# A change to a kernel

A Trainium2 kernel in raw Bass. Each change is traced through the code before it is run; then its result is given, and at the end why.

## The inputs

From the reference program:

~~~python
D_MODEL = 1024
BATCH = 1
SEQ = 1024
DEPTH = 1
HEAD_DIM = 64
DIL_GROUPS = ((128, 1), (512, 4), (2048, 16))
N_DIL = len(DIL_GROUPS)
DIL_HEADS = 8
SWA_WINDOW = 128
SWA_Q_HEADS = 8
SWA_KV_HEADS = 2
SWA_GROUP = SWA_Q_HEADS // SWA_KV_HEADS
BLOCK = 128
ROPE_THETA = 10000.0
MEM_LEN = 256
X_HEADS = 4
X_HEAD_DIM = D_MODEL // X_HEADS
D_FF = 4 * D_MODEL
EPS = 1e-6
N_BRANCH = 2
DIL_WIDTH = N_DIL * DIL_HEADS * HEAD_DIM
DIL_OUT = DIL_HEADS * HEAD_DIM
SWA_Q_WIDTH = SWA_Q_HEADS * HEAD_DIM
SWA_KV_WIDTH = SWA_KV_HEADS * HEAD_DIM
GATE_WIDTH = N_BRANCH * D_MODEL
IN_WIDTH = 3 * DIL_WIDTH + SWA_Q_WIDTH + 2 * SWA_KV_WIDTH + GATE_WIDTH
kernel_name = "hybrid_dilated_swa_sink_gated_block"
_drawn_inputs = setup_inputs
def setup_inputs(seed: int = 0) -> dict:
    key = jax.random.key(seed)
    ks = jax.random.split(key, 20)
    f32 = jnp.float32
    def nrm(k, shape, fan_in):
        return jax.random.normal(k, shape, f32) * (fan_in ** -0.5)
    def gain(k, shape):
        return 1.0 + 0.01 * jax.random.normal(k, shape, f32)
    x = jax.random.normal(ks[0], (BATCH, SEQ, D_MODEL), f32)
    mem = jax.random.normal(ks[1], (BATCH, MEM_LEN, D_MODEL), f32)
    start = jax.random.randint(ks[2], (BATCH,), 0, 4096, dtype=jnp.int32)
    positions = start[:, None] + jnp.arange(SEQ, dtype=jnp.int32)[None, :]
    return {
        "x": x,
        "mem": mem,
        "positions": positions,
        "g_mix": gain(ks[3], (DEPTH, D_MODEL)),
        "w_in": nrm(ks[4], (DEPTH, D_MODEL, IN_WIDTH), D_MODEL),
        "b_gate": 0.01 * jax.random.normal(ks[5], (DEPTH, N_BRANCH, D_MODEL), f32),
        "sink": 0.5 * jax.random.normal(ks[6], (DEPTH, SWA_Q_HEADS), f32),
        "w_branch_a": nrm(ks[7], (DEPTH, DIL_OUT, D_MODEL), DIL_OUT),
        "w_branch_b": nrm(ks[8], (DEPTH, SWA_Q_WIDTH, D_MODEL), SWA_Q_WIDTH),
        "w_out": nrm(ks[9], (DEPTH, D_MODEL, D_MODEL), D_MODEL),
        "g_cross": gain(ks[10], (DEPTH, D_MODEL)),
        "g_mem": gain(ks[11], (DEPTH, D_MODEL)),
        "w_cq": nrm(ks[12], (DEPTH, D_MODEL, D_MODEL), D_MODEL),
        "w_ckv": nrm(ks[13], (DEPTH, D_MODEL, 2 * D_MODEL), D_MODEL),
        "w_co": nrm(ks[14], (DEPTH, D_MODEL, D_MODEL), D_MODEL),
        "g_mlp": gain(ks[15], (DEPTH, D_MODEL)),
        "w_1": nrm(ks[16], (DEPTH, D_MODEL, D_FF), D_MODEL),
        "w_2": nrm(ks[17], (DEPTH, D_FF, D_MODEL), D_FF),
        "g_final": gain(ks[18], (D_MODEL,)),
    }
def setup_inputs(seed=0):
    import zlib
    import numpy as np
    out = dict(_drawn_inputs(seed))
    spreads = {}
    factors = {'g_mix': 8.0,
     'b_gate': 8.0,
     'sink': 34.525,
     'g_cross': 8.0,
     'g_mem': 8.0,
     'g_mlp': 32.802,
     'g_final': 33.971}
    for name, (base, spread) in spreads.items():
        noise = np.random.default_rng([zlib.crc32(name.encode()), seed]).standard_normal(out[name].shape)
        drawn = base * np.exp(spread * noise) if base else spread * noise
        out[name] = __import__('jax').numpy.asarray(drawn.astype(out[name].dtype))
    for name, factor in factors.items():
        out[name] = (out[name] * factor).astype(out[name].dtype)
    return out
~~~

## The kernel

This version passes the check below. Parts that the changes do not touch are left out, as marked.

~~~python
from contextlib import ExitStack
import concourse.bass as bass
from concourse import mybir
F32 = mybir.dt.float32
F32R = mybir.dt.float32r
I32 = mybir.dt.int32
ACT = mybir.ActivationFunctionType
ALU = mybir.AluOpType
AX_X = mybir.AxisListType.X
P = 128
S = 1024
D = 1024
NT = S // P
KD = D // P
HALF = 512
HD = 64
DIL = (1, 4, 16)
PAIRS = 4
MEM = 256
# ... lines 20 to 33 left out
VW = HD + 1
# ... lines 35 to 39 left out
N_GATE = 42
N_OUT = N_GATE + 24
N_KV = N_OUT + 8
N_CQ = N_KV + 16
# ... lines 44 to 49 stand in the diff
F_AT = [("F0", 5, 1), ("F1", 6, 1)]
def wait_apart(engine, sem, value, passed):
    engine.wait_ge(sem, value)
    if not isinstance(value, int):
        engine.sem_inc(passed, 1)
class Step:
    def __init__(self, u, g, kinds, c=None, f=None, swa=None):
# ... lines 57 to 59 left out
        at = T_AT + V_AT * ("V" in kinds) + C_AT * (c is not None) + F_AT * (f is not None)
        self.turns = [x[0] for x in sorted(at, key=lambda x: (x[1], x[2]))]
        self.place = {x[0]: x[1:] for x in at}
        self.n = (u + 1) * 3 if "V" in kinds else 39 + (swa if swa is not None else 0)
    def at(self, slot, part):
# ... lines 65 to 77 left out
def hybrid_block(nc, x, mem, positions, g_mix, w_in, b_gate, sink, w_branch, w_out,
                 g_cross, g_mem, w_cq, w_ckv, w_co, g_mlp, w_1, w_2, g_final, rope_const, out):
    ctx = ExitStack()
    with ctx:
        def sb(stack, name, shape, dt=F32):
            return stack.enter_context(nc.sbuf_tensor(name, shape, dt))
        def sem(name):
            return ctx.enter_context(nc.semaphore(name))
        act_hi = sb(ctx, "act_hi", [P, KD, S], F32R)
        act_lo = sb(ctx, "act_lo", [P, KD, S], F32R)
        raw = sb(ctx, "raw", [P, 3, 1024])
# ... lines 89 to 104 left out
        ring_hi, ring_lo = new("ring_hi", 3, 1024, dt=F32R), new("ring_lo", 3, 1024, dt=F32R)
# ... lines 106 to 137 left out
        merged = new("merged", KD, S)
        new("pad_g1", MIDDLE - KD * S)
        ab_hi, ab_lo = new("ab_hi", 8, S, dt=F32R), new("ab_lo", 8, S, dt=F32R)
# ... lines 141 to 145 left out
        c_hi, c_lo = new("c_hi", 8, 1024, dt=F32R), new("c_lo", 8, 1024, dt=F32R)
        xb = new("xb", 2, D)
        resid.close()
        xt = [xa[:, t, :] for t in range(6)] + [xb[:, t, :] for t in range(2)]
        norms, new = layout()
        new("pad_n0", LOWER)
        mem_hi, mem_lo = new("mem_hi", KD, MEM, dt=F32R), new("mem_lo", KD, MEM, dt=F32R)
        xn2, gain_x, gain_m = new("xn2", 2, D), new("gain_x", D), new("gain_m", D)
# ... lines 154 to 156 left out
        OT = new("OT", KD, S)
# ... lines 158 to 161 left out
        qx = new("qx", 4, S)
        cross.close()
        mlp, new = layout()
        new("pad_m0", LOWER)
        hid_hi, hid_lo = new("hid_hi", 4, S, dt=F32R), new("hid_lo", 4, S, dt=F32R)
        new("pad_m1", MIDDLE - KD * S)
# ... lines 168 to 173 stand in the diff
                 scratch.rearrange("(m j r) g s -> m j r g s", j=8, r=2)]
        bank = [ctx.enter_context(nc.psum_tensor(f"bank{b}", [P, HALF], F32)) for b in range(8)]
        g_bank, s_bank, t_bank, o_bank = bank[0:2], bank[2:4], bank[4:6], bank[6:8]
# ... lines 177 to 182 stand in the diff
        rope_in, rope_sin, rope_tab = sem("rope_in"), sem("rope_sin"), sem("rope_tab")
        v_read, r_read, r_out = sem("v_read"), sem("r_read"), sem("r_out")
        vt_done, v_ready = sem("vt_done"), sem("v_ready")
        s_done, mx_done, neg_done, p_ready = sem("s_done"), sem("mx_done"), sem("neg_done"), sem("p_ready")
        t_unit, pt_ready, o_done, o_read = sem("t_unit"), sem("pt_ready"), sem("o_done"), sem("o_read")
        st_ready, ex_w, ex_r = sem("st_ready"), sem("ex_w"), sem("ex_r")
        o0_ready, o_scaled, tc_done, c_read = sem("o0_ready"), sem("o_scaled"), sem("tc_done"), sem("c_read")
        gd_ready, ge_ready = sem("gd_ready"), sem("ge_ready")
        kdup = sem("kdup")
        passed = [sem(f"passed{e}") for e in range(4)]
        tf_done, f_read, f_diff, f_exp, f_scaled = (sem(k) for k in ("tf_done", "f_read", "f_diff", "f_exp", "f_scaled"))
        dv = sem("dv")
        ab_h, ab_l, gates_done, y_done = (sem(k) for k in ("ab_h", "ab_l", "gates_done", "y_done"))
        g_sig, g_mul, mg_done = sem("g_sig"), sem("g_mul"), sem("mg_done")
        sp_hi, sp_lo, rg_done, rx_done = (sem(k) for k in ("sp_hi", "sp_lo", "rg_done", "rx_done"))
        xt_in, gx_in, gm_in, mem_in, gf_in = sem("xt_in"), sem("gx_in"), sem("gm_in"), sem("mem_in"), sem("gf_in")
        kv_done, kv_out, vxt_done, vx_out = (sem(k) for k in ("kv_done", "kv_out", "vxt_done", "vx_out"))
        qx_done, qx_out, xs_done, xm_done, xng_done = (sem(k) for k in ("qx_done", "qx_out", "xs_done", "xm_done", "xng_done"))
        xp_done, xr_done, xp_ready, xp_tr, xp_out, xo_done, xo_out = (
# ... lines 202 to 207 left out
        def col(w, c0, n=P):
            return w.rearrange("(k p) c -> p k c", p=P)[:, :, c0:c0 + n] if isinstance(c0, int) \
                else w.rearrange("(k p) c -> p k c", p=P)[:, :, bass.ds(c0, n)]
        @block.sync
        def _(sp_):
# ... lines 213 to 225 left out
            sp_.dma_start(rope_c[:, :], rope_const).then_inc(consts_in, 16)
            sp_.dma_start(sink8[:, :], sink.partition_broadcast(P)).then_inc(consts_in, 16)
            sp_.dma_start(bg[:, :], b_gate).then_inc(consts_in, 16)
            for t in range(4, NT):
                sp_.wait_ge(xn_done, t - 3)
                sp_.dma_start(AT[:, t % 4, :], xv[t]).then_inc(x_in[t % 4], 16)
# ... lines 232 to 234 left out
            with sp_.Fori(1, PAIRS) as hp:
                for g in G3:
                    for k, c0 in enumerate((V_OFF, K_OFF, 0)):
                        load(hp * 9 + 3 * g + k, k, col(wi, hp * P + (c0 + g * 512)))
            load(36, 0, col(wi, SV_OFF))
            load(37, 1, col(wi, SK_OFF))
            for hp in range(PAIRS):
                load(38 + hp, (38 + hp) % 3, col(wi, SQ_OFF + hp * P))
            with sp_.Fori(0, KD) as j:
                load(j * 3 + N_GATE, 0, col(wi, j * P + G_OFF))
# ... lines 245 to 260 stand in the diff
                    load2(i * 8 + (N_MLP + m), m % 2, col(w_1, i * FB + m * P))
                for m in range(4):
                    load2(i * 8 + (N_MLP + 4 + m), m % 2, w_2[bass.ds(i * FB + m * P, P), :])
            for t in range(NT):
                sp_.wait_ge(xn_done, 27 + t)
                sp_.dma_start(out[t * P:t * P + P, :], xt[t]).then_inc(out_done, 16)
            sp_.wait_ge(out_done, NT * 16)
        @block.gpsimd
        def _(pool):
# ... lines 270 to 286 left out
            def split(n, slot, turn, kind):
                pool.wait_ge(raw_in[slot], (turn + 1) * 16)
                if not (isinstance(n, int) and n < 3):
                    wait_apart(pool, half_done, (n - 2) * 2, passed[1])
                src, hi, lo = raw[:, slot, :], ring_hi[:, slot, :], ring_lo[:, slot, :]
# ... lines 292 to 297 left out
                for b in range(2):
                    pool.tensor_copy(part[1][b], part[0][b]).then_inc(w_hi, 1)
                pool.wait_ge(w_hi, (n + 1) * 2)
                for b in range(2):
                    pool.tensor_tensor(part[2][b], part[0][b], part[1][b].bitcast(F32), ALU.subtract)\
                        .then_inc(w_ready, 1)
            for k, kind in enumerate("VKQ"):
                split(k, k, 0, kind)
            with pool.Fori(1, 13) as u:
                for k, kind in enumerate("VKQ"):
# ... lines 308 to 350 stand in the diff
            if g == 1:
                return buf.rearrange("p (r b m) -> p b m r", r=4, b=2)[:, h]
            return buf.rearrange("p (r m) -> p m r", r=16)[:, 32 * h:32 * h + 32]
        def plain(buf, g):
            return buf if g == 0 else buf.rearrange("p (m r) -> p m r", r=DIL[g])
        def by_tokens(buf, g, h):
            if g == 0:
                return buf[:, HALF * h:HALF * h + HALF]
# ... lines 359 to 365 left out
        def _(act):
            def square(q, src):
                act.activation(xn[q % 2][:, :], src, ACT.Square, accum_out=ss[:, q % 8:q % 8 + 1]).then_inc(sq_done, 1)
# ... lines 369 to 468 left out
            for i in range(8):
                act.activation(ab_hi[:, i, :], AT[:, i, :] if i < 4 else BT[i - 4], ACT.Copy).then_inc(ab_h, 1)
            def gates(j):
                for half in range(2):
                    if not (isinstance(j, int) and j == 0):
                        act.wait_ge(mg_done, j * 2 + (half - 1))
                    for b in range(2):
                        wait_apart(act, gates_done, j * 4 + (2 * half + b + 1), passed[3])
                        bias = bg[:, KD * b + j:KD * b + j + 1] if isinstance(j, int) else bg[:, bass.ds(j + KD * b, 1)]
                        act.activation(sg[:, half, b, :], bank[4 * half + b][:, :], ACT.Sigmoid, bias=bias).then_inc(g_sig, 1)
            gates(0)
# ... lines 480 to 487 stand in the diff
                    else:
# ... lines 489 to 506 stand in the diff
            def norm_hi2(q, hi, t):
                for b in range(2):
                    act.wait_ge(nt_done, 2 * q + b + 1)
# ... lines 510 to 534 stand in the diff
                    act.wait_ge(vxt_done, a - 1)
                act.activation(spare[:, MEM * (a % 2):MEM * (a % 2) + MEM], bank[a % 4][:, 0:MEM], ACT.Copy).then_inc(kv_out, 1)
# ... lines 537 to 542 stand in the diff
                    if m >= 4 and half == 0:
                        act.wait_ge(xs_done, 4 * (m // 2 - 1))
                    act.activation(qx[:, m % 4, half * HALF:half * HALF + HALF], bank[(2 * m + half) % 4][:, :], ACT.Copy)\
                        .then_inc(qx_out, 1)
            XP = spare[:, 0:HALF].rearrange("p (t m) -> p t m", t=2)
# ... lines 548 to 554 left out
            def cross_out(v):
                act.wait_ge(xp_tr, v + 1)
                if v:
                    act.wait_ge(xo_done, v)
                act.activation(spare[:, HALF:2 * HALF], bank[6][:, :], ACT.Copy).then_inc(xp_out, 1)
            queries(0)
            queries(1)
            for v in range(16):
                cross_exp(v)
                if v:
                    cross_out(v - 1)
                if v % 4 == 1 and v < 12:
                    queries(v // 4 * 2 + 2)
# ... lines 568 to 574 stand in the diff
            def hidden(i):
                for m in range(4):
                    for half in range(2):
# ... lines 578 to 580 left out
                        act.activation(spare[:, half * HALF:half * HALF + HALF], bank[e % 4][:, :], ACT.Relu)\
                            .then_inc(relu_done, 1)
                        act.wait_ge(relu_done, i * 8 + (e + 1))
                        if e == 0:
                            act.wait_ge(rg_done, i * 16 + 32)
                        act.activation(hid_hi[:, m, half * HALF:half * HALF + HALF],
                                       spare[:, half * HALF:half * HALF + HALF], ACT.Square).then_inc(hsq_done, 1)
            with act.Fori(0, FF // FB) as i:
# ... lines 589 to 595 stand in the diff
                act.activation(raw[:, t % 2, :], xt[t], ACT.Square, accum_out=ss[:, t:t + 1]).then_inc(sq_done, 1)
                root(26 + t, t)
        @block.vector
        def _(dve):
            count = [0, 0]
            def chain(ins):
                ins.then_inc(dv, 1)
                count[0] += 1
                dve.wait_ge(dv, count[1] + count[0])
            gains = O1[:, :, :].rearrange("p a b -> p (a b)")[:, 0:D]
            def rsqrt(q, c=None):
                c = q % 8 if c is None else c
                c = slice(c, c + 1)
                if q:
                    dve.wait_ge(xn_done, q)
# ... lines 611 to 766 left out
            def cross_o(dve, v):
                h, pair = divmod(v, 4)
                dve.wait_ge(xo_done, v + 1)
                dve.tensor_copy(OT[:, 2 * h:2 * h + 2, pair * MEM:pair * MEM + MEM],
                                bank[7][:, :].rearrange("p (d c) -> p d c", d=2)).then_inc(xo_out, 1)
# ... lines 772 to 782 left out
            count[0], count[1] = before + DVE_CHAIN * (PAIRS - 1), 0
# ... lines 784 to 786 left out
            for h in range(2):
                window_rows(3, h, h)
            for i in range(8):
# ... lines 790 to 797 stand in the diff
                        dve.tensor_tensor(sg[:, half, b, :], sg[:, half, b, :], bank[4 * half + 2 + b][:, :], ALU.mult)\
                            .then_inc(g_mul, 1)
                    dve.wait_ge(g_mul, j * 4 + (2 * half + 2))
                    cols = slice(half * HALF, half * HALF + HALF)
                    dst = merged[:, j, cols] if isinstance(j, int) else merged[:, bass.ds(j, 1), cols]
                    a_, b_ = sg[:, half, 0, :], sg[:, half, 1, :]
                    if not isinstance(j, int):
                        a_, b_ = a_.unsqueeze(1), b_.unsqueeze(1)
                    dve.tensor_tensor(dst, a_, b_, ALU.add).then_inc(mg_done, 1)
            def split_lo(p, src, ks):
                for k in ks:
                    dve.wait_ge(sp_hi, 8 * p + k + 1)
                    dve.tensor_tensor(act_lo[:, k, :], src[:, k, :], act_hi[:, k, :].bitcast(F32), ALU.subtract)\
                        .then_inc(sp_lo, 1)
            dve.wait_ge(ab_l, 8)
# ... lines 813 to 820 stand in the diff
                                         op0=ALU.mult, op1=ALU.mult).then_inc(xn_done, 1)
            def norm_lo2(q, hi, lo, t):
                for b in range(2):
                    dve.wait_ge(hi_done, 2 * q + b + 1)
                    dst = (slice(None), slice(4 * b, 4 * b + 4), slice(t * P, t * P + P))
                    dve.tensor_tensor(lo[dst], bank[4 + (2 * q + b) % 4][:, :].rearrange("p (k c) -> p k c", k=4),
                                      hi[dst].bitcast(F32), ALU.subtract).then_inc(lo_done, 1)
            def add_x(count, r, b, t, nh):
                dve.wait_ge(rg_done, count + (r + 1))
# ... lines 830 to 855 stand in the diff
            for v in range(16):
                h, pair = divmod(v, 4)
                dve.wait_ge(xs_done, v + 1)
                if v >= 2:
                    dve.wait_ge(xp_done, 2 * (v - 1))
                dve.tensor_reduce(xm[:, v % 2, :], bank[4 + v % 2][:, :].rearrange("p (t m) -> p t m", t=2), AX_X,
# ... lines 862 to 882 left out
            def block_sums(i, last=False):
                for r in range(16):
                    t, nh = divmod(r, 2)
# ... lines 886 to 904 left out
        def _(pe):
            def product(dst, w_slot, c, k, half):
                cols = slice(half * HALF, half * HALF + HALF)
# ... lines 908 to 1039 left out
            def norm_turn(q):
                pe.wait_ge(xn_done, q + 1)
                for b in range(2):
                    if 2 * q + b >= 6:
                        pe.wait_ge(lo_done, 2 * q + b - 5)
                    for k in range(4):
                        mm = pe.transpose(bank[2 + (2 * q + b) % 6][:, k * P:k * P + P],
# ... lines 1047 to 1050 left out
            first = projection(0, 0, "V", 0)
# ... lines 1052 to 1071 left out
            def three(dst, wh, wl, ah, al, first, last, swap=False):
                for n, (w, a_) in enumerate(((wh, ah), (wh, al), (wl, ah))):
                    lhs, rhs = (a_, w) if swap else (w, a_)
                    mm = pe.matmul(dst, lhs, rhs, start=first and n == 0, stop=last and n == 2)
                return mm
            def gate(j, half, b):
                if half == 0:
                    pe.wait_ge(w_ready, (j * 3 + (N_GATE + b + 1)) * 2)
                if b == 0 and not (isinstance(j, int) and j == 0):
                    pe.wait_ge(mg_done, j * 2 + (half - 1))
                cols = slice(half * HALF, half * HALF + HALF)
                for k in range(KD):
                    ks = slice(k * P, k * P + P)
# ... lines 1085 to 1101 stand in the diff
                between()
                gate(j, 1, 0)
                gate(j, 1, 1)
                pe.wait_ge(w_ready, (j * 3 + (N_GATE + 3)) * 2)
                branches(j, 0)
                branches(j, 1)
            def last_window():
                for h in range(2):
# ... lines 1110 to 1126 stand in the diff
                    for k in range(KD):
                        if r == 0:
                            pe.wait_ge(sp_lo, 8 * p + k + 1)
# ... lines 1130 to 1152 stand in the diff
                               k == 0, k == KD - 1)
                mm.then_inc(kv_done, 1)
            def memory_rows(a):
                pe.wait_ge(kv_out, KD + a + 1)
                if a >= 4:
                    pe.wait_ge(vx_out, a - 3)
                else:
                    pe.wait_ge(lo_done, 36)
                for mt in range(2):
                    mm = pe.transpose(bank[4 + a % 4][:, mt * P:mt * P + P],
                                      spare[:, MEM * (a % 2) + mt * P:MEM * (a % 2) + mt * P + P], ident[:, :])
                mm.then_inc(vxt_done, 1)
# ... lines 1165 to 1171 stand in the diff
                    memory_rows(a - KD - 1)
            memory_rows(KD - 1)
            def queries(m):
                for half in range(2):
                    cols = slice(half * HALF, half * HALF + HALF)
                    for k in range(KD):
                        ks = slice(k * P, k * P + P)
                        wh, wl = c_hi[:, m % 4, ks], c_lo[:, m % 4, ks]
# ... lines 1180 to 1186 stand in the diff
                            if n == 2 and k == KD - 1:
                                mm.then_inc(qx_done, 1)
                            yield
            def cross_scores(v):
                h, pair = divmod(v, 4)
                if pair == 0:
# ... lines 1193 to 1195 left out
                for t in range(2):
                    for kk in range(2):
                        mm = pe.matmul(bank[4 + v % 2][:, t * MEM:t * MEM + MEM],
                                       qx[:, (2 * h + kk) % 4, (2 * pair + t) * P:(2 * pair + t + 1) * P],
                                       kx[:, 2 * h + kk, :], start=kk == 0, stop=kk == 1)
                mm.then_inc(xs_done, 1)
            XP = spare[:, 0:HALF].rearrange("p (t m) -> p t m", t=2)
            def cross_turn(v):
# ... lines 1204 to 1206 left out
                for mt in range(2):
                    for t in range(2):
                        mm = pe.transpose(bank[6][:, mt * MEM + t * P:mt * MEM + t * P + P],
                                          XP[:, t, mt * P:mt * P + P], ident[:, :])
                mm.then_inc(xp_tr, 1)
            def cross_weighted(v):
# ... lines 1213 to 1215 left out
                for dd in range(2):
                    for mt in range(2):
                        mm = pe.matmul(bank[7][:, dd * MEM:dd * MEM + MEM], vx[:, mt, (2 * h + dd) * P:(2 * h + dd + 1) * P],
# ... lines 1219 to 1235 left out
            residual(1)
            norm_turn2(25)
            def block_products(i):
                for m in range(4):
# ... lines 1240 to 1246 stand in the diff
                            pe.wait_ge(rx_done, 32)
                        cols = slice(half * HALF, half * HALF + HALF)
                        for k in range(KD):
                            ks = slice(k * P, k * P + P)
# ... lines 1251 to 1257 stand in the diff
                    for q in range(4):
                        if r == 0:
                            pe.wait_ge(sp_lo, i * 8 + (16 + 2 * q + 2))
                        mm = three(bank[4 + r % 4][:, :], c_hi[:, 4 + q, nh * HALF:nh * HALF + HALF],
                                   c_lo[:, 4 + q, nh * HALF:nh * HALF + HALF], hid_hi[:, q, t * P:t * P + P],
                                   hid_lo[:, q, t * P:t * P + P], q == 0, q == 3, swap=True)
                    mm.then_inc(rg_done, 1)
# ... lines 1265 to 1286 left out
~~~

## The check

Each version is built for the chip and then run in the instruction-level simulator with its race detector on. The run must end, and the outputs must be finite and agree with the reference within bounds. A version can fail by a data race, a semaphore race, a deadlock, NaN or inf, wrong values, a read of memory that it has not written, or a refusal by the build. The simulator fills memory that was never written with NaN and refuses most reads of bytes that still belong to an earlier tile.

## Change 1, to the kernel above

~~~diff
--- before.py
+++ after.py
@@ -44,6 +44,18 @@
 N_CO = N_CQ + 8
 N_MLP = N_CO + 8
 N_END = N_MLP + 64
+SIDE = (N_CQ - N_OUT) // 2
+RAW_KV = N_OUT // 3 + 3
+RAW_CQ = RAW_KV + 4
+def ready(n):
+    if isinstance(n, int) and N_OUT <= n < N_CQ:
+        n = N_OUT + (n - N_OUT) // 2
+    elif not isinstance(n, int) or n >= N_CQ:
+        n = n - SIDE
+    return (n + 1) * 2
+NORMS_OUT = [(0, 4, 5), (1, 5, 6), (2, 6, 7), (3, 7, 8), ("m0", 8, 9), (4, 9, 10), ("m1", 10, 11), (5, 11, 12),
+             (6, 13, 14), (7, 15, None)]
+NORMS_CO = [n for n in NORMS_OUT if n[0] not in ("m0", "m1")]
 T_AT = [(f"T{j - 1}", j, 0) for j in range(1, NT + 1)]
 V_AT = [("V0", 3, 1), ("V1", 4, 1)]
 C_AT = [("C0", 6, 1), ("C1", 7, 0), ("C2", 7, 1), ("C3", 8, 0), ("C4", 8, 1), ("C5", 8, 1)]
@@ -168,6 +180,7 @@
         gain_f = new("gain_f", D)
         mlp.close()
         spare = raw[:, 2, :]
+        kraw = [raw[:, 0, :], raw[:, 1, :], qx[:, 2, :], qx[:, 3, :]]
         scratch = nc.dram_tensor("scratch", (S, 3, 4), F32, kind="Internal").ap()
         g_sum = [scratch.rearrange("(j m) g s -> m j g s", m=P),
                  scratch.rearrange("(b m r) g s -> m r b g s", b=2, r=4),
@@ -177,6 +190,8 @@
         consts_in, x_in = sem("consts_in"), [sem(f"x_in{t}") for t in range(4)]
         raw_in = [sem(f"raw_in{s}") for s in range(3)]
         w_hi, w_ready, half_done = sem("w_hi"), sem("w_ready"), sem("half_done")
+        side_hi, side_ready, a_done = sem("side_hi"), sem("side_ready"), sem("a_done")
+        kraw_in = {s: sem(f"kraw_in{s}") for s in (2, 3)}
         made = sem("made")
         sq_done, rt_done, xn_done, nt_done = sem("sq_done"), sem("rt_done"), sem("xn_done"), sem("nt_done")
         hi_done, lo_done, var_done = sem("hi_done"), sem("lo_done"), sem("var_done")
@@ -245,16 +260,39 @@
                 load(j * 3 + (N_GATE + 1), 1, col(wi, j * P + (G_OFF + D)))
                 load(j * 3 + (N_GATE + 2), 2, col(w_branch, j * P))
             def load2(n, slot, src):
-                wait_apart(sp_, w_ready, (n - 1) * 2, passed[0])
+                wait_apart(sp_, w_ready, ready(n - 2), passed[0])
                 sp_.dma_start(raw[:, slot, :].rearrange("p (k c) -> p k c", k=src.shape[1]) if len(src.shape) == 3
                               else raw[:, slot, :], src).then_inc(raw_in[slot], 16)
             def columns(n0, w, tiles):
                 with sp_.Fori(0, tiles // 2) as j:
                     for k in range(2):
                         load2(j * 2 + (n0 + k), k, col(w, j * (2 * P) + k * P))
-            columns(N_OUT, w_out, KD)
-            columns(N_KV, w_ckv, 2 * KD)
-            columns(N_CQ, w_cq, KD)
+            for j in range(KD):
+                n = N_OUT + j
+                if j in (4, 6):
+                    sp_.wait_ge(side_ready, j // 2 - 1)
+                else:
+                    sp_.wait_ge(w_ready, ready(n - 3))
+                sp_.dma_start(raw[:, n % 3, :].rearrange("p (k c) -> p k c", k=KD), col(w_out, j * P)).then_inc(raw_in[n % 3], 16)
+            def load_kv(a, slot, column):
+                sp_.dma_start(kraw[slot].rearrange("p (k c) -> p k c", k=KD), col(w_ckv, column))\
+                    .then_inc(raw_in[slot] if slot < 2 else kraw_in[slot], 16)
+            for a in range(4):
+                sp_.wait_ge(*((w_ready, ready(N_KV - 2)), (side_ready, 4), (rg_done, 16), (rg_done, 16))[a])
+                load_kv(a, a, a * P)
+            with sp_.Fori(0, 3) as i:
+                for k in range(4):
+                    if k % 2 == 0:
+                        wait_apart(sp_, w_ready, i * 4 + (ready(N_KV) + k), passed[0])
+                    else:
+                        wait_apart(sp_, side_ready, i * 2 + (5 + k // 2), passed[0])
+                    load_kv(i * 4 + (4 + k), k, i * (4 * P) + (4 + k) * P)
+            for m in range(2):
+                sp_.wait_ge(*((w_ready, ready(N_CQ - 4)), (side_ready, SIDE - 1))[m])
+                sp_.dma_start(raw[:, m, :].rearrange("p (k c) -> p k c", k=KD), col(w_cq, m * P)).then_inc(raw_in[m], 16)
+            with sp_.Fori(1, KD // 2) as j:
+                for k in range(2):
+                    load2(j * 2 + (N_CQ + k), k, col(w_cq, j * (2 * P) + k * P))
             columns(N_CO, w_co, KD)
             with sp_.Fori(0, FF // FB) as i:
                 for m in range(4):
@@ -308,43 +346,47 @@
                     split(u * 3 + k, k, u, kind)
             for n in (39, 40, 41):
                 split(n, n % 3, n // 3, "Q")
-            def split_plain(n, raw_slot, turn, hi, lo, before, used):
-                pool.wait_ge(raw_in[raw_slot], (turn + 1) * 16)
+            def split_plain(count, filled, turn, src, hi, lo, before, used):
+                pool.wait_ge(filled, (turn + 1) * 16)
                 wait_apart(pool, before, used, passed[1])
-                src = raw[:, raw_slot, :]
                 for b in (slice(0, 512), slice(512, 1024)):
                     pool.tensor_copy(hi[:, b], src[:, b]).then_inc(w_hi, 1)
-                pool.wait_ge(w_hi, (n + 1) * 2)
+                pool.wait_ge(w_hi, count)
                 for b in (slice(0, 512), slice(512, 1024)):
                     pool.tensor_tensor(lo[:, b], src[:, b], hi[:, b].bitcast(F32), ALU.subtract).then_inc(w_ready, 1)
+            def split_gate(n, k, turn, before, used):
+                split_plain((n + 1) * 2, raw_in[k], turn, raw[:, k, :], ring_hi[:, k], ring_lo[:, k], before, used)
             for k in range(3):
-                split_plain(N_GATE + k, k, N_GATE // 3, ring_hi[:, k], ring_lo[:, k], half_done, 2 * (N_GATE + k - 2))
+                split_gate(N_GATE + k, k, N_GATE // 3, half_done, 2 * (N_GATE + k - 2))
             with pool.Fori(1, KD) as j:
                 for k in range(3):
                     before, used = ((gates_done, j * 4 - 1), (gates_done, j * 4), (y_done, j * 2))[k]
-                    split_plain(j * 3 + (N_GATE + k), k, j + N_GATE // 3, ring_hi[:, k], ring_lo[:, k], before, used)
-            def split_c(n, slot, before, used, pair=None):
-                turn = N_OUT // 3 + (n - N_OUT) // 2 if pair is None else pair
-                split_plain(n, slot % 2, turn, c_hi[:, slot], c_lo[:, slot], before, used)
-            def turns(n0, j):
-                return N_OUT // 3 + (n0 - N_OUT) // 2 + j // 2
+                    split_gate(j * 3 + (N_GATE + k), k, j + N_GATE // 3, before, used)
+            for j in range(0, KD, 2):
+                n = N_OUT + j
+                split_plain(ready(n), raw_in[n % 3], n // 3, raw[:, n % 3, :], c_hi[:, j], c_lo[:, j],
+                            *((a_done, 2) if j < 4 else (y_done, 16)))
+            def split_kv(a, slot, turn, before, used):
+                split_plain(a + ready(N_KV), raw_in[0] if slot == 0 else kraw_in[2], turn, kraw[slot],
+                            c_hi[:, slot], c_lo[:, slot], before, used)
+            for a in (0, 2):
+                split_kv(a, a, RAW_KV if a == 0 else 0, rg_done, 15)
+            with pool.Fori(0, 3) as i:
+                for k in (0, 2):
+                    split_kv(i * 4 + (4 + k), k, i + (RAW_KV + 1 if k == 0 else 1), kv_done, i * 4 + (k + 1))
+            def split_c(n, slot, before, used, turn=None):
+                turn = RAW_CQ + (n - N_CQ) // 2 if turn is None else turn
+                split_plain(ready(n), raw_in[slot % 2], turn, raw[:, slot % 2, :], c_hi[:, slot], c_lo[:, slot], before, used)
             for j in range(KD):
-                split_c(N_OUT + j, j, y_done, 16)
-            for j in range(4):
-                split_c(N_KV + j, j, rg_done, 15)
-            with pool.Fori(0, 4) as i:
-                for j in range(4):
-                    split_c(i * 4 + (N_KV + 4 + j), j, kv_done, i * 4 + (j + 1), i * 2 + turns(N_KV + 4, j))
-            for j in range(4):
-                split_c(N_CQ + 4 + j, j, qx_done, 2 * j + 2)
+                split_c(N_CQ + j, j % 4, *((kv_done, 13 + j) if j < 4 else (qx_done, 2 * (j - 3))))
             for j in range(KD):
-                split_c(N_CO + j, j, qx_done if j < 4 else xo_done, 2 * (j + 5) if j < 4 else 16)
+                split_c(N_CO + j, j, *((qx_done, 2 * (j + 5)) if j < 4 else (xo_done, 16)))
             for j in range(8):
                 split_c(N_MLP + j, j, rg_done, 31 if j < 4 else 32)
             with pool.Fori(1, FF // FB) as i:
                 for j in range(8):
                     split_c(i * 8 + (N_MLP + j), j, *((h_done, i * 8 + (2 * j - 6)) if j < 4 else (rg_done, i * 16 + 32)),
-                            i * 4 + turns(N_MLP, j))
+                            i * 4 + (RAW_CQ + (N_MLP + j - N_CQ) // 2))
         def ordered(buf, g, h):
             if g == 0:
                 return buf[:, HALF * h:HALF * h + HALF]
@@ -480,8 +522,18 @@
             with act.Fori(1, KD - 1) as j:
                 gates(j)
             gates(KD - 1)
-            def split_hi(p, src):
-                for k in range(KD):
+            def side_split(i, filled, turn, src, slot, before, used):
+                act.wait_ge(filled, (turn + 1) * 16)
+                act.wait_ge(before, used)
+                act.activation(c_hi[:, slot, :], src, ACT.Copy).then_inc(side_hi, 1)
+            def side_out(j):
+                n = N_OUT + j
+                side_split(j // 2, raw_in[n % 3], n // 3, raw[:, n % 3, :], j, *((a_done, 2) if j < 4 else (y_done, 16)))
+            def side_kv(a):
+                side_split(4 + a // 2, raw_in[1] if a % 4 == 1 else kraw_in[3], (RAW_KV if a % 4 == 1 else 0) + a // 4,
+                           kraw[a % 4], a % 4, *((kv_done, a - 3) if a >= 4 else (rg_done, 15)))
+            def split_hi(p, src, ks):
+                for k in ks:
                     if p == 0:
                         act.wait_ge(mg_done, 2 * k + 2)
                         act.wait_ge(gates_done, 32)
@@ -489,18 +541,23 @@
                         act.wait_ge(xo_out, 4 * (k // 2 + 1))
                         act.wait_ge(qx_done, 16)
                     act.activation(act_hi[:, k, :], src[:, k, :], ACT.Copy).then_inc(sp_hi, 1)
-            split_hi(0, merged)
+            split_hi(0, merged, range(KD - 1))
+            side_out(1)
+            side_out(3)
+            split_hi(0, merged, range(KD - 1, KD))
             act.wait_ge(y_done, 16)
             act.wait_ge(mg_done, 16)
             for t in range(NT):
                 act.dma_start(xt[t], x[t * P:t * P + P, :]).then_inc(xt_in, 16)
             act.wait_ge(sp_lo, 8)
+            act.dma_start(gain_x[:, :], g_cross.partition_broadcast(P)).then_inc(gx_in, 16)
             act.dma_start(gain_m[:, :], g_mem.partition_broadcast(P)).then_inc(gm_in, 16)
-            act.dma_start(gain_x[:, :], g_cross.partition_broadcast(P)).then_inc(gx_in, 16)
-            act.wait_ge(w_ready, 2 * N_OUT)
+            side_out(5)
+            side_out(7)
+            act.wait_ge(side_ready, 3)
             act.dma_start(spare, mem[0:P, :]).then_inc(mem_in, 16)
-            def norm_act(q, src, ready, count, hi, t):
-                act.wait_ge(ready, count)
+            def norm_act(q, src, ready_, count):
+                act.wait_ge(ready_, count)
                 act.wait_ge(nt_done, 2 * (q - 1))
                 act.activation(xn2[:, q % 2, :], src, ACT.Square, accum_out=ss[:, q % 8:q % 8 + 1]).then_inc(sq_done, 1)
                 root(q)
@@ -510,25 +567,30 @@
                     act.activation(hi[:, 4 * b:4 * b + 4, t * P:t * P + P],
                                    bank[4 + (2 * q + b) % 4][:, :].rearrange("p (k c) -> p k c", k=4),
                                    ACT.Copy).then_inc(hi_done, 1)
-            norm_act(8, spare, mem_in, 16, None, 0)
-            act.wait_ge(xn_done, 9)
-            act.dma_start(spare, mem[P:2 * P, :]).then_inc(mem_in, 16)
-            norm_act(9, spare, mem_in, 32, None, 0)
-            norm_hi2(8, mem_hi, 0)
             def norms(p):
-                q0 = 10 + 8 * p
-                for t in range(NT):
-                    norm_act(q0 + t, xt[t], rx_done, 16 * p + (t + 5 if t < 4 else 2 * t + 2), None, 0)
-                    if t:
-                        norm_hi2(q0 + t - 1, act_hi, t - 1)
-                    elif p == 0:
-                        norm_hi2(9, mem_hi, 1)
-                norm_hi2(q0 + 7, act_hi, 7)
+                last = None
+                for q, (t, r, _) in enumerate((NORMS_OUT, NORMS_CO)[p], 8 + 10 * p):
+                    if p == 0 and t == 7:
+                        side_kv(1)
+                        side_kv(3)
+                    if t in ("m0", "m1"):
+                        norm_act(q, spare, mem_in, 16 if t == "m0" else 32)
+                        if t == "m0":
+                            act.wait_ge(xn_done, q + 1)
+                            act.dma_start(spare, mem[P:2 * P, :]).then_inc(mem_in, 16)
+                    else:
+                        norm_act(q, xt[t], rx_done, 16 * p + r + 1)
+                    if last is not None:
+                        norm_hi2(q - 1, *last)
+                    last = (mem_hi, int(t[1])) if t in ("m0", "m1") else (act_hi, t)
+                norm_hi2(q, *last)
             norms(0)
             act.wait_ge(rg_done, 16)
             for a in range(KD):
                 act.wait_ge(kv_done, a + 1)
                 act.activation(kx[:, a, :], bank[a % 4][:, 0:MEM], ACT.Copy).then_inc(kv_out, 1)
+                if a % 2:
+                    side_kv(a + 4)
             for a in range(KD):
                 act.wait_ge(kv_done, KD + a + 1)
                 if a >= 2:
@@ -537,6 +599,8 @@
                 act.wait_ge(vxt_done, a + 1)
                 act.activation(vx[:, :, a * P:a * P + P], bank[4 + a % 4][:, 0:2 * P].rearrange("p (a d) -> p a d", a=2),
                                ACT.Copy).then_inc(vx_out, 1)
+                if a in (1, 3):
+                    side_kv(KD + a + 4)
             def queries(m):
                 for half in range(2):
                     act.wait_ge(qx_done, 2 * m + half + 1)
@@ -568,7 +632,7 @@
                 if v % 4 == 3 and v < 12:
                     queries(v // 4 * 2 + 3)
             cross_out(15)
-            split_hi(1, OT)
+            split_hi(1, OT, range(KD))
             act.wait_ge(sp_lo, 16)
             act.dma_start(gain_x[:, :], g_mlp.partition_broadcast(P)).then_inc(gx_in, 16)
             norms(1)
@@ -589,7 +653,7 @@
                 hidden(i)
             act.wait_ge(h_done, 64)
             act.dma_start(gain_f[:, :], g_final.partition_broadcast(P)).then_inc(gf_in, 16)
-            act.wait_ge(w_ready, 2 * N_END)
+            act.wait_ge(w_ready, ready(N_END - 1))
             for t in range(NT):
                 act.wait_ge(rx_done, 32 + 16 * 7 + 2 * t + 2)
                 act.wait_ge(xn_done, 26 + t)
@@ -790,8 +854,8 @@
                 dve.wait_ge(ab_h, i + 1)
                 dve.tensor_tensor(ab_lo[:, i, :], AT[:, i, :] if i < 4 else BT[i - 4], ab_hi[:, i, :].bitcast(F32),
                                   ALU.subtract).then_inc(ab_l, 1)
-            def merge(j):
-                for half in range(2):
+            def merge(j, halves=(0, 1)):
+                for half in halves:
                     dve.wait_ge(y_done, j * 2 + (half + 1))
                     for b in range(2):
                         dve.wait_ge(g_sig, j * 4 + (2 * half + b + 1))
@@ -813,8 +877,20 @@
             merge(0)
             with dve.Fori(1, KD - 1) as j:
                 merge(j)
-            merge(KD - 1)
-            split_lo(0, merged, range(KD))
+            def side_lo(i, src, slot):
+                dve.wait_ge(side_hi, i + 1)
+                dve.tensor_tensor(c_lo[:, slot, :], src, c_hi[:, slot, :].bitcast(F32), ALU.subtract).then_inc(side_ready, 1)
+            def side_out(j):
+                side_lo(j // 2, raw[:, (N_OUT + j) % 3, :], j)
+            def side_kv(a):
+                side_lo(4 + a // 2, kraw[a % 4], a % 4)
+            split_lo(0, merged, range(4))
+            merge(KD - 1, (0,))
+            split_lo(0, merged, range(4, KD - 1))
+            merge(KD - 1, (1,))
+            side_out(1)
+            side_out(3)
+            split_lo(0, merged, range(KD - 1, KD))
             def normed(q, src, gain):
                 rsqrt(q)
                 dve.scalar_tensor_tensor(out=xn2[:, q % 2, :], in0=src, scalar=rs[:, q % 8:q % 8 + 1], in1=gain,
@@ -830,26 +906,38 @@
                 c = slice(nh * HALF, nh * HALF + HALF)
                 dve.tensor_tensor(xt[t][:, c], xt[t][:, c], bank[b][:, :], ALU.add).then_inc(rx_done, 1)
             def residual(p):
-                q0 = 10 + 8 * p
+                norms_, q0 = (NORMS_OUT, NORMS_CO)[p], 8 + 10 * p
                 dve.wait_ge(gx_in, 16 * (p + 1))
                 for r, (t, nh) in enumerate(RESIDUAL):
+                    if p == 0 and r in (0, 2):
+                        side_out(5 + r)
+                    if p == 0 and r == 15:
+                        side_kv(1)
+                        side_kv(3)
                     if p:
                         dve.wait_ge(rx_done, 16 * p + r)
                     add_x(16 * p, r, r % 4, t, nh)
-                    if p == 0 and r == 1:
-                        dve.wait_ge(gm_in, 16)
-                        normed(8, spare, gain_m[:, :])
-                    if p == 0 and r == 3:
-                        normed(9, spare, gain_m[:, :])
-                        norm_lo2(8, mem_hi, mem_lo, 0)
-                    if nh:
-                        dve.wait_ge(rx_done, 16 * p + r + 1)
-                        normed(q0 + t, xt[t], gain_x[:, :])
-                        if t:
-                            norm_lo2(q0 + t - 1, act_hi, act_lo, t - 1)
-                        elif p == 0:
-                            norm_lo2(9, mem_hi, mem_lo, 1)
-                norm_lo2(q0 + 7, act_hi, act_lo, 7)
+                    for i, (what, at, _) in enumerate(norms_):
+                        if at == r:
+                            if what in ("m0", "m1"):
+                                dve.wait_ge(gm_in, 16)
+                                normed(q0 + i, spare, gain_m[:, :])
+                            else:
+                                dve.wait_ge(rx_done, 16 * p + r + 1)
+                                normed(q0 + i, xt[what], gain_x[:, :])
+                            if i:
+                                last_lo(norms_[i - 1][0], q0 + i - 1)
+                if p == 0:
+                    last_lo(7, 17)
+                    for a in range(5, 2 * KD, 2):
+                        side_kv(a)
+                else:
+                    last_lo(7, 25)
+            def last_lo(what, q):
+                if what in ("m0", "m1"):
+                    norm_lo2(q, mem_hi, mem_lo, int(what[1]))
+                else:
+                    norm_lo2(q, act_hi, act_lo, what)
             dve.wait_ge(xt_in, NT * 16)
             residual(0)
             XP = spare[:, 0:HALF].rearrange("p (t m) -> p t m", t=2)
@@ -1085,17 +1173,20 @@
                     mm = three(bank[4 * half + b][:, :], ring_hi[:, b, ks], ring_lo[:, b, ks],
                                act_hi[:, k, cols], act_lo[:, k, cols], k == 0, k == KD - 1)
                 mm.then_inc(gates_done, 1)
+            def branch(half, b, first=False):
+                cols = slice(half * HALF, half * HALF + HALF)
+                for k in range(4):
+                    n = 4 * b + k
+                    if first:
+                        pe.wait_ge(ab_l, n + 1)
+                    ks = slice(n * P, n * P + P)
+                    mm = three(bank[4 * half + 2 + b][:, :], ring_hi[:, 2, ks], ring_lo[:, 2, ks],
+                               ab_hi[:, n, cols], ab_lo[:, n, cols], k == 0, k == 3)
+                return mm
             def branches(j, half):
-                cols = slice(half * HALF, half * HALF + HALF)
-                for b in range(2):
-                    for k in range(4):
-                        n = 4 * b + k
-                        if isinstance(j, int) and j == 0 and half == 0:
-                            pe.wait_ge(ab_l, n + 1)
-                        ks = slice(n * P, n * P + P)
-                        mm = three(bank[4 * half + 2 + b][:, :], ring_hi[:, 2, ks], ring_lo[:, 2, ks],
-                                   ab_hi[:, n, cols], ab_lo[:, n, cols], k == 0, k == 3)
-                mm.then_inc(y_done, 1)
+                first = isinstance(j, int) and j == 0 and half == 0
+                branch(half, 0, first)
+                branch(half, 1, first).then_inc(y_done, 1)
             def gate_tile(j, between=lambda: None):
                 gate(j, 0, 0)
                 gate(j, 0, 1)
@@ -1110,17 +1201,26 @@
                     window_turn(3, h, t_bank[h])
                 pe.wait_ge(f_read, 8)
             gate_tile(0, last_window)
-            with pe.Fori(1, KD) as j:
+            with pe.Fori(1, KD - 1) as j:
                 gate_tile(j)
+            for half in range(2):
+                for b in range(2):
+                    gate(KD - 1, half, b)
+            pe.wait_ge(w_ready, N_OUT * 2)
+            for b in range(2):
+                for half in range(2):
+                    branch(half, b).then_inc(y_done if b else a_done, 1)
             def wide(ring, k, nh):
                 return ring[:, 4 * nh:4 * nh + 4, k * P:k * P + P]
             def residual(p):
-                q0 = 10 + 8 * p
+                norms_, q0 = (NORMS_OUT, NORMS_CO)[p], 8 + 10 * p
                 for r, (t, nh) in enumerate(RESIDUAL):
                     if r == 0:
                         pe.wait_ge(mg_done, 16) if p == 0 else pe.wait_ge(qx_out, 16)
                     if r in (0, 4):
-                        pe.wait_ge(w_ready, 2 * ((N_OUT, N_CO)[p] + 4 * nh + 4))
+                        pe.wait_ge(w_ready, ready((N_OUT + 2, N_CO + 3)[p] + 4 * nh))
+                        if p == 0:
+                            pe.wait_ge(side_ready, 2 * nh + 2)
                     if r >= 4:
                         pe.wait_ge(rx_done, 16 * p + r - 3)
                     rows = slice(t * P, t * P + P)
@@ -1130,23 +1230,25 @@
                         mm = three(bank[r % 4][:, :].rearrange("p (s c) -> p s c", s=4), wide(c_hi, k, nh), wide(c_lo, k, nh),
                                    act_hi[:, k, rows], act_lo[:, k, rows], k == 0, k == KD - 1, swap=True)
                     mm.then_inc(rg_done, 1)
-                    if p == 0 and r in (2, 4):
-                        norm_turn2(8 + (r == 4))
-                    if r in (5, 6, 7, 8, 10, 12, 14):
-                        norm_turn2(q0 + {5: 0, 6: 1, 7: 2, 8: 3, 10: 4, 12: 5, 14: 6}[r])
+                    for i, (_, _, at) in enumerate(norms_):
+                        if at == r:
+                            norm_turn2(q0 + i)
             def norm_turn2(q):
                 pe.wait_ge(xn_done, q + 1)
                 for b in range(2):
-                    pe.wait_ge(lo_done, 2 * q + b - 3 if q > 9 else 2 * 8)
+                    pe.wait_ge(lo_done, max(2 * q + b - 3, 2 * 8))
                     for k in range(4):
                         mm = pe.transpose(bank[4 + (2 * q + b) % 4][:, k * P:k * P + P],
                                           xn2[:, q % 2, (4 * b + k) * P:(4 * b + k + 1) * P], ident[:, :])
                     mm.then_inc(nt_done, 1)
             residual(0)
             pe.wait_ge(rx_done, 16)
-            pe.wait_ge(lo_done, 20)
-            def memory_tile(n, m):
-                pe.wait_ge(w_ready, (n + 1) * 2)
+            pe.wait_ge(lo_done, 30)
+            def memory_tile(a, m):
+                if a % 2:
+                    pe.wait_ge(side_ready, 4 + a // 2 + 1)
+                else:
+                    pe.wait_ge(w_ready, ready(N_KV + a))
                 for k in range(KD):
                     ks = slice(k * P, k * P + P)
                     mm = three(bank[m][:, 0:MEM], c_hi[:, m, ks], c_lo[:, m, ks], mem_hi[:, k, :], mem_lo[:, k, :],
@@ -1165,7 +1267,7 @@
             for a in range(2 * KD):
                 if a >= 4:
                     pe.wait_ge(kv_out, a - 3)
-                memory_tile(N_KV + a, a % 4)
+                memory_tile(a, a % 4)
                 if a == 1:
                     norm_turn2(17)
                 if a > KD:
@@ -1180,7 +1282,7 @@
                         for n, (w, a_) in enumerate(((wh, act_hi), (wh, act_lo), (wl, act_hi))):
                             if n == 0 and k == 0:
                                 if half == 0:
-                                    pe.wait_ge(w_ready, 2 * (N_CQ + m + 1))
+                                    pe.wait_ge(w_ready, ready(N_CQ + m))
                                 pe.wait_ge(*((qx_out, 2 * m + half - 3) if m >= 2 else (kv_out, 16)))
                             mm = pe.matmul(bank[(2 * m + half) % 4][:, :], w, a_[:, k, cols],
                                            start=n == 0 and k == 0, stop=n == 2 and k == KD - 1)
@@ -1240,7 +1342,7 @@
                     for half in range(2):
                         e = 2 * m + half
                         if half == 0:
-                            pe.wait_ge(w_ready, i * 16 + 2 * (N_MLP + m + 1))
+                            pe.wait_ge(w_ready, i * 16 + ready(N_MLP + m))
                         pe.wait_ge(sp_lo, i * 8 + (16 + e - 3))
                         if m == 0:
                             pe.wait_ge(lo_done, 52 if half else 44)
@@ -1251,7 +1353,7 @@
                             mm = three(bank[e % 4][:, :], c_hi[:, m, ks], c_lo[:, m, ks], act_hi[:, k, cols],
                                        act_lo[:, k, cols], k == 0, k == KD - 1)
                         mm.then_inc(h_done, 1)
-                pe.wait_ge(w_ready, i * 16 + 2 * (N_MLP + 8))
+                pe.wait_ge(w_ready, i * 16 + ready(N_MLP + 7))
                 for r in range(16):
                     t, nh = divmod(r, 2)
                     pe.wait_ge(rx_done, i * 16 + (32 + r - 3))
~~~

### Trace

1. Hunks, in diff order.
 - Constants: `SIDE`=12, `RAW_KV`=25, `RAW_CQ`=29, `ready(n)`, and the norm tables.
 - Buffers and semaphores: `kraw` over `raw` slots 0 and 1 and `qx` 2 and 3; `side_hi`, `side_ready`, `a_done`, `kraw_in`.
 - Sync: new loads for w_out, w_ckv and w_cq.
 - GpSimd: splits only even w_out and w_ckv tiles.
 - ScalarE: `side_split` writes the hi part of odd tiles, and `norms` is reordered.
 - VectorE: `side_lo` writes their lo part, and the last merge is halved.
 - TensorE: the last gate tile is reordered, with changed waits in residual, memory and query products.

2. Values of `ready`. Gate tile 65 gives 132. Tiles 66/67 give 134, 68/69 give 136, 72/73 give 140, 74 gives 142, 86 gives 154, 89 gives 156, 90 gives 158 and 169 gives 316. GpSimd adds 2 per even tile in 66..89, so tile 66 brings 134 and memory tile a brings `a + ready(N_KV)`=142+a. `w_hi` counts alike. The register form `n - SIDE` is used only for n ≥ 90 (`load2` first passes 92-2=90). All agree.

3. w_out raw slots. Tiles 66..73 use n%3 = 0,1,2,0,1,2,0,1, at turns 22,22,22,23,23,23,24,24. Does each load wait for the old occupant's reader?
 - j=0,1,2: 128, 130, 132, which are tiles 63, 64, 65.
 - j=3: 134, the reader of tile 66.
 - j=4, slot 1, occupant j=1: `side_ready` 1.
 - j=5: ready(68)=136.
 - j=6, occupant j=3: `side_ready` 2.
 - j=7, occupant j=4: 138.
 Each matches, and slots 0 and 1 then stand at turn 25 = `RAW_KV`.

4. w_ckv loads. a=0 waits 140 (tile 72), and a=1 waits `side_ready` 4 (tile 73). Loop i=0: a=4 waits 142, a=5 waits side 5, a=6 waits 144, a=7 waits side 6. Last trip i=2: 150, 9, 152, 10, the readers of a=8..11. Then w_cq m=0 waits 154 (a=12) and m=1 waits side 11 (a=13). Four fills per slot bring turn 29 = `RAW_CQ`. No fill overtakes a wait on the same semaphore, since each load follows the previous reader's finish.

5. `kraw[2]` and `kraw[3]` lie on `qx`, whose layout is partly in left-out lines. The loads wait `rg_done` 16, after every residual(0) product. If `qx` covers upper `c` slots, that wait closes it. Their last readers are GpSimd a=14 and VectorE a=15; TensorE waits for both before those tiles, and queries(2), which writes qx[2], follows `qx_done`. That end is ordered. Whether `qx` could touch `xn2`, live until norm_turn2(17), is not printed. The `norms` buffers after LOWER total 32 KiB, as OT does, and `gain_x` is reloaded only once OT has been split (`sp_lo` 16), which suggests that OT, not `qx`, shares those bytes.

6. Last gate tile. TensorE runs gates (7,0,0),(7,0,1),(7,1,0),(7,1,1), waits 132, then branch halves 0,1 for b=0 (`a_done` 1,2) and 0,1 for b=1 (`y_done` 15,16). Could `y_done` 15 release half 0 too early? Banks 2 and 3 are both complete, because matmuls complete in program order. Their previous contents were read by `mg_done` 13, which the gates waited for.

7. The writing of c slots 0..3 now starts after `a_done` 2 rather than `y_done` 16. Still read then are ab_hi and ab_lo 4..7. Both pairs are [8, S] beside [8, 1024] of equal dtype, so safety needs equal starts. The `resid` pads are left out; `pad_g1` puts ab after MIDDLE, and nothing printed contradicts equality.

8. VectorE and ScalarE around this. ScalarE does hi 0..6 (`mg_done` up to 14, `gates_done` 32), side_out(1), side_out(3), then hi 7 (`mg_done` 16). VectorE does lo 0..3, merge half 0, lo 4..6, merge half 1, side lo 1 and 3, then lo 7. Neither `mg_done` 16 nor the side splits wait on each other, so there is no cycle. `act_lo` is overwritten after `sp_hi`, hence after all gates.

9. Start of residual(0). `gain_x` is issued before side_out(5), so VectorE's `gx_in` wait is met; then side_out(5) at r=0 and 7 at r=2. TensorE waits 136 and side 2 at r=0, 140 and side 4 at r=4. The mem load into `spare` waits `side_ready` 3, which is tile 71, slot 2's last occupant.

10. Norm sequence q=8..17: x0..x3, m0, x4, m1, x5, x6, x7. At r=8, ScalarE squares m0 (q=12) and waits `xn_done` 13 before reloading `spare`. VectorE gives 13 and only then waits for hi of q=11, so nothing blocks. norm_act(12) needs `nt_done` 22, turned after r=7. m1 (q=14) needs 26, turned after r=9. norm_turn2(14) waits `lo_done` 25 and 26, which are q=12's and guard the same banks. The second pass starts at q=18 and ends at 25, keeping the final 26.

11. Possible deadlock at r=15: VectorE waits for side_kv(3), ScalarE waits `kraw_in[3]`, and sync waits `rg_done` 16. TensorE's r=15 needs `rx_done` 12 and norm_turn2(16), which needs `xn_done` 17 from r=13 and `lo_done` 30. norm_hi2(15), feeding q=15's lo, precedes side_kv on ScalarE. So TensorE reaches 16 and the chain resolves.

12. Memory products. `lo_done` 30 is q=14, the second mem tile. Tile 1 needs side 5, then norm_turn2(17) releases norm_hi2(17) and VectorE's last lo. ScalarE side_kv(5) follows kx 1 and waits `kv_done` 2; 7, 9 and 11 follow with 4, 6 and 8. The second loop's a=0 needs tile 9, already split. side_kv(13) after a=1 needs 10, and a=3 needs memory_rows(3) after tile 12, even and waiting `kv_done` 9. side_kv(15) needs 12. There is no cycle, and `side_hi` reaches 12 in VectorE's order.

13. Later tiles. GpSimd w_cq j=0..3 wait `kv_done` 13..16, and j=4..7 wait `qx_done` 2..8. w_co and MLP turns continue from 29 in twos. The new ScalarE copies and VectorE subtracts use SBUF f32/f32r operands, like existing ones. lo is formed from the stored hi, so rounding is covered.

14. Weighing. No count fails, and the orderings close by hand. The riskiest new access is the DMA into `qx` slots 2 and 3 at `rg_done` 16, closed on its printed side by that wait; next is `a_done` 2 for c slots 0..3. Both rest partly on left-out layout. The forecast is that the version should pass.

Verdict before the run: it passes the check (chance of passing: 83 in 100).

### Result

The version passed the check.

## Why change 1 passed

A near version failed with a data race:

~~~text
RaceCondition: Single-core race (core 0)
WRITE(c_hi) without proper synchronization with prior op READ(ab_hi) which is PE instruction #4490, but this WRITE is only synchronized with PE instructions through #4484.
Prior Instruction I-8552 :  PE Matmult out=[dt.float32@bank6_set:[[512, 128], [1, 512]]] in=[dt.float32r@ab_hi_set+1536:[[8192, 128], [1, 512]], dt.float32r@ring_lo_set+2176:[[3072, 128], [1, 128]]] start_tensor_calc=False stop_tensor_calc=False tile_size=(128, 128) tile_position=(0, 0) 
[cut]
~~~

From that version to this one:

~~~diff
--- before.py
+++ after.py
@@ -366,5 +366,5 @@
                 n = N_OUT + j
                 split_plain(ready(n), raw_in[n % 3], n // 3, raw[:, n % 3, :], c_hi[:, j], c_lo[:, j],
-                            *((a_done, 1) if j < 4 else (y_done, 16)))
+                            *((a_done, 2) if j < 4 else (y_done, 16)))
             def split_kv(a, slot, turn, before, used):
                 split_plain(a + ready(N_KV), raw_in[0] if slot == 0 else kraw_in[2], turn, kraw[slot],
@@ -529,5 +529,5 @@
             def side_out(j):
                 n = N_OUT + j
-                side_split(j // 2, raw_in[n % 3], n // 3, raw[:, n % 3, :], j, *((a_done, 1) if j < 4 else (y_done, 16)))
+                side_split(j // 2, raw_in[n % 3], n // 3, raw[:, n % 3, :], j, *((a_done, 2) if j < 4 else (y_done, 16)))
             def side_kv(a):
                 side_split(4 + a // 2, raw_in[1] if a % 4 == 1 else kraw_in[3], (RAW_KV if a % 4 == 1 else 0) + a // 4,
~~~

The easiest place to break was the early reuse of `c_hi` and `c_lo` slots 0 to 3. The change starts to fill them once the b = 0 branches end, instead of after `y_done` 16.

TensorE runs `for b in range(2):` outside `for half in range(2):`, so `a_done` 1 covers only half 0 of b = 0. Half 1 still reads slots 0 to 3 of `ab_hi` and `ab_lo`. The line `*((a_done, 2) if j < 4 else (y_done, 16))`, on GpSimd and in ScalarE's `side_out`, waits for both halves. The increment rides on a matmul, and the Trainium skill's TensorE page says matmuls complete in program order, so `a_done` 2 covers every b = 0 read.

The near version waited for `a_done` 1. Its message names a read into bank6 (`4 * half + 2 + b` with half 1, b 0), `ab_hi` offset 1536 (slot 1, columns from 512) and `ring_lo` offset 2176 (slot 2, block 1). Synchronisation reached #4484. Six matmuls on, #4490 is the third product of k = 1 in that half, if #4484 carries the increment. The message thus shows `c_hi` sharing bytes with `ab_hi`; which engine wrote is cut off.

The deciding rule, every reader finished before the bytes are rewritten, comes from the message; the count 2 comes from the code.

On a chip. No chip run of this version is shown, and a pass in the simulator leaves that open.

The trace in hindsight. The forecast was right. Steps 6 and 7 decided it: step 6 gives the order, `a_done` 1 and 2 for the two b = 0 halves, and step 7 names what is still read, slots 4 to 7. Step 7 could have said outright that a count of 1 would leave half 1 reading slots 0 to 3.

Steps 5 and 7 rested on left-out layout lines. Step 5's account of what shares bytes with `OT` and `qx` was a guess. The pass settles, for the checker, that the DMAs into `qx` slots 2 and 3 at `rg_done` 16 meet no live data, and that the slot starts suit `a_done` 2. It also settles the cycles traced in steps 11 and 12.

To carry over. When a buffer's refill is moved from the end of a matmul sequence to a partial count, list which matmuls each count covers and check that every half still reading the shared slots lies at or below the awaited value.
